# A change to a kernel

A Trainium2 kernel in Tile for eight cores. Each change is traced through the code before it is run; then its result is given, and at the end why.

## The inputs

From the reference program:

~~~python
D_MODEL = 1024
BATCH = 1
SEQ = 1024
DEPTH = 1
D_MIX = D_MODEL
MLA_HEADS = 4
MLA_NOPE = 128
MLA_ROPE = 64
MLA_QK = MLA_NOPE + MLA_ROPE
MLA_V = 128
MLA_Q_LORA = 384
MLA_KV_LORA = 256
DIFF_HEADS = 4
DIFF_DQK = 64
DIFF_DV = 2 * DIFF_DQK
IN_MLA = MLA_Q_LORA + MLA_KV_LORA + MLA_ROPE
IN_DIFF_Q = DIFF_HEADS * 2 * DIFF_DQK
IN_DIFF_V = DIFF_HEADS * DIFF_DV
IN_COLS = IN_MLA + 2 * IN_DIFF_Q + IN_DIFF_V
ROPE_THETA = 10000.0
Q_BLOCK = 128
RMS_EPS = 1e-6
PEER_HEADS = 8
PEER_NKEYS = 128
PEER_EXPERTS = PEER_NKEYS * PEER_NKEYS
PEER_DK_HALF = 128
PEER_TOPK = 16
PEER_CHUNK = 128
ADA_INIT = 0.2
kernel_name = "hybrid_mla_diffattn_peer_adaln"
_drawn_inputs = setup_float32
def setup_float32(seed: int = 0) -> dict:
    key = jax.random.key(0)
    keys = iter(jax.random.split(key, 40))
    def nrm(shape, scale):
        return jax.random.normal(next(keys), shape, jnp.float32) * scale
    def gain(shape):
        return 1.0 + nrm(shape, 0.02)
    L = DEPTH
    return {
        'x': nrm((BATCH, SEQ, D_MODEL), 1.0),
        'c': nrm((BATCH, D_MODEL), 1.0),
        'ada_w': nrm((L, D_MODEL, 6 * D_MODEL), ADA_INIT * D_MODEL ** -0.5),
        'ada_b': nrm((L, 6 * D_MODEL), 0.02),
        'norm1_g': gain((L, D_MODEL)),
        'w_in': nrm((L, D_MODEL, IN_COLS), D_MODEL ** -0.5),
        'mla_q_lat_g': gain((L, MLA_Q_LORA)),
        'mla_w_q_up': nrm((L, MLA_Q_LORA, MLA_HEADS * MLA_QK), MLA_Q_LORA ** -0.5),
        'mla_kv_lat_g': gain((L, MLA_KV_LORA)),
        'mla_w_kv_up': nrm((L, MLA_KV_LORA, MLA_HEADS * (MLA_NOPE + MLA_V)), MLA_KV_LORA ** -0.5),
        'mla_q_g': gain((L, MLA_QK)),
        'mla_k_g': gain((L, MLA_QK)),
        'diff_q_g': gain((L, DIFF_DQK)),
        'diff_k_g': gain((L, DIFF_DQK)),
        'diff_lq1': nrm((L, DIFF_DQK), 0.1),
        'diff_lk1': nrm((L, DIFF_DQK), 0.1),
        'diff_lq2': nrm((L, DIFF_DQK), 0.1),
        'diff_lk2': nrm((L, DIFF_DQK), 0.1),
        'diff_subln_g': gain((L, DIFF_DV)),
        'w_out': nrm((L, D_MIX, D_MODEL), D_MIX ** -0.5),
        'norm2_g': gain((L, D_MODEL)),
        'peer_w_q': nrm((L, D_MODEL, PEER_HEADS * 2 * PEER_DK_HALF), D_MODEL ** -0.5),
        'peer_sub_keys': nrm((L, PEER_HEADS, 2, PEER_NKEYS, PEER_DK_HALF), PEER_DK_HALF ** -0.5),
        'peer_u': nrm((L, PEER_EXPERTS, D_MODEL), D_MODEL ** -0.5),
        'peer_v': nrm((L, PEER_EXPERTS, D_MODEL), PEER_HEADS ** -0.5),
    }
def setup_float32(seed=0):
    import zlib
    import numpy as np
    out = dict(_drawn_inputs(seed))
    spreads = {}
    factors = {'ada_b': 3.459,
     'norm1_g': 8.0,
     'mla_q_lat_g': 8.0,
     'mla_w_q_up': 6.224,
     'mla_kv_lat_g': 8.0,
     'mla_w_kv_up': 3.774,
     'mla_q_g': 8.0,
     'mla_k_g': 8.0,
     'diff_q_g': 8.0,
     'diff_k_g': 8.0,
     'diff_lq1': 64.0,
     'diff_lk1': 8.0,
     'diff_lq2': 8.0,
     'diff_lk2': 4.58,
     'diff_subln_g': 59.139,
     'norm2_g': 8.0,
     'peer_u': 2.927}
    for name, (base, spread) in spreads.items():
        noise = np.random.default_rng([zlib.crc32(name.encode()), seed]).standard_normal(out[name].shape)
        drawn = base * np.exp(spread * noise) if base else spread * noise
        out[name] = __import__('jax').numpy.asarray(drawn.astype(out[name].dtype))
    for name, factor in factors.items():
        out[name] = (out[name] * factor).astype(out[name].dtype)
    return out
def setup_inputs():
    return {k: jnp.asarray(v).astype(jnp.bfloat16) for k, v in setup_float32(0).items()}
~~~

## The kernel

This version passes the check below. Parts that the changes do not touch are left out, as marked.

~~~python
import math
import numpy as np
from concourse import mybir
import concourse.bass as bass
from concourse.masks import make_identity
F32 = mybir.dt.float32
BF = mybir.dt.bfloat16
FH = mybir.dt.float16
I32 = mybir.dt.int32
U32 = mybir.dt.uint32
ALU = mybir.AluOpType
AF = mybir.ActivationFunctionType
AX = mybir.AxisListType
ET = mybir.EngineType
G = [list(range(8))]
ALLC = ("core_a", "core_b", "hbm")
EPS = 1e-6
NP_ = 8
def input_shard_spec():
    return {
        "ada_w": (None, None, ALLC),
        "ada_b": (None, ALLC),
    }
def rope_np():
    half = 32
    inv = 1.0 / (np.float32(10000.0) ** (np.arange(half, dtype=np.float32) / np.float32(half)))
    ang = np.arange(1024, dtype=np.float32)[:, None] * inv[None, :].astype(np.float32)
    return np.ascontiguousarray(np.concatenate([np.cos(ang), np.sin(ang)], axis=1).astype(np.float32))
def flag_np():
    f = np.zeros((8, 128, 4), np.float32)
    f[0:4, :, 0] = 1.0
    f[0:4, :, 2:4] = 1.0
    f[4:8, 0:64, 0] = 1.0
    f[4:8, :, 1] = 1.0
    f[4:8, 64:128, 3] = 1.0
    return np.ascontiguousarray(f.reshape(1024, 4))
def kernel(tc, ins, outs):
    nc = tc.nc
    V, S, PO, PE, SY = nc.vector, nc.scalar, nc.gpsimd, nc.tensor, nc.sync
    DI = mybir.DependencyInfo
    SYNC = DI(mybir.DependencyClass.Sync, mybir.DependencyReason.DATA)
    NOSYNC = DI(mybir.DependencyClass.NoSync, mybir.DependencyReason.DATA)
    def after(bi, other, how=SYNC):
        tc.add_manual_dep(bi.ins, other.ins.name, how, reason="order")
    chain = []
    depth = [2]
    def bulk(out, in_):
        bi = SY.dma_start(out=out, in_=in_)
        if len(chain) >= depth[0]:
            after(bi, chain[-depth[0]])
        chain.append(bi)
    def exchange(dst, src, stream=None, **kw):
        with tc.collective(replica_groups=G, shared_outs=[dst], sems=1, stream=stream) as cc:
            inc = cc.remote_dma_broadcast_einops(dst, src, remote_sem=cc.sems[0], **kw)
            cc.wait_inc(cc.sems[0], inc, acquire=[dst])
    rope_d = nc.inline_tensor(rope_np(), name="rope_tab")
    flag_d = nc.inline_tensor(flag_np(), name="flag_tab")
    with tc.sbuf_pool(name="per", bufs=1) as per, tc.psum_pool(name="psum", bufs=1) as pp, \
            tc.tile_pool(name="dram", bufs=1, space=bass.MemoryType.DRAM) as dr:
        g2_d = dr.tile([1, 1024], F32, name="g2_d")
        def big(shape, dt=F32):
            return pp.tile(shape, dt, name="big", tag="big", bufs=2)
        def us(shape, dt=F32):
            return pp.tile(shape, dt, name="us", tag="us", bufs=2)
        def sm(shape, dt=F32):
            return pp.tile(shape, dt, name="sm", tag="sm", bufs=2)
        idF = per.tile([128, 128], F32, name="idF")
        idB = per.tile([128, 128], BF, name="idB")
        idH = per.tile([128, 128], FH, name="idH")
# ... lines 70 to 72 left out
        maskB = per.tile([128, 128], BF, name="maskB")
# ... lines 74 to 76 left out
        onesB = per.tile([128, 128], BF, name="onesB")
        V.memset(onesB[:], 1.0 / 1024.0)
        onesF = per.tile([128, 128], F32, name="onesF")
        V.memset(onesF[:], 1.0)
        iotaI = per.tile([128, 128], I32, name="iotaI")
        PO.iota(iotaI[:], [[1, 128]], base=0, channel_multiplier=0)
        iotaB = per.tile([128, 128], BF, name="iotaB")
        V.tensor_copy(iotaB[:], iotaI[:])
        eT = per.tile([128, 64], F32, name="eT")
        PO.memset(eT[:], math.e)
        x2T = per.tile([128, 8, 128], F32, name="x2T")
        h2T = per.tile([128, 2, 8, 64], FH, name="h2T")
        modall = per.tile([128, 8, 6], F32, name="modall")
        prm = per.tile([128, 38], F32, name="prm")
        epsT = per.tile([128, 1], F32, name="epsT")
        V.memset(epsT[:], EPS)
        wA = per.tile([128, 8, 2240], BF, name="wA", tag="A")
        skT = per.tile([128, 16, 128], BF, name="skT")
        h2x = [per.tile([128, 8, 512 - 256 * i], FH, name=f"h2x{i}") for i in range(2)]
        mu = tc.alloc_tile_pool(name="mu", bufs=1, side="left")
        uTs = [mu.tile([128, 8, 8, 128], BF, name=f"uT{i}", tag=f"uT{i}") for i in range(2)]
        mg = tc.alloc_tile_pool(name="mg", bufs=1, side="left")
        fr = tc.alloc_tile_pool(name="front", bufs=1, side="right")
        f1 = tc.alloc_tile_pool(name="front1", bufs=1, side="left")
        if True:
            SL = 5 * 128
            snd = f1.tile([128, 8, SL], FH, name="snd")
            crow = f1.tile([8, 128], BF, name="crow")
# ... lines 105 to 107 left out
            prow = f1.tile([16, 128], BF, name="prow")
            prow0 = f1.tile([14, 128], BF, name="prow0")
            S.dma_start(out=prow0[0:6, :], in_=ins["ada_b"][0].rearrange("(b p) -> b p", p=128))
            for h in range(3):
                a_ = mg.tile([128, 8, 256], BF, name="ada", tag="ust", bufs=8)
# ... lines 113 to 115 left out
            xt = f1.tile([128, 1024], BF, name="xt")
            xo = fr.tile([128, 1024], BF, name="xo")
# ... lines 118 to 120 left out
            rope = f1.tile([128, 64], F32, name="rope")
            PO.dma_start(out=rope[:], in_=rope_d[bass.ds(pid * 128, 128), :])
            flg = fr.tile([128, 8], F32, name="flg")
# ... lines 124 to 131 left out
            gq = f1.tile([128, 4, 64], BF, name="gq")
# ... lines 133 to 135 left out
            lq = f1.tile([128, 4, 64], BF, name="lq")
# ... lines 137 to 139 left out
            wqu = f1.tile([128, 3, 768], BF, name="wqu")
            wku = f1.tile([128, 2, 1024], BF, name="wku")
# ... lines 142 to 154 left out
            sk_rows = fr.tile([128, 16, 128], BF, name="sk_rows")
# ... lines 156 to 159 left out
            silu = f1.tile([128, 8], FH, name="silu")
# ... lines 161 to 169 left out
            ab = f1.tile([128, 14], F32, name="ab")
            V.tensor_copy(ab[:], ps0[:])
            modm = fr.tile([128, 6], F32, name="modm")
# ... lines 173 to 177 left out
            st = f1.tile([128, 64], F32, name="st")
            tt = f1.tile([128, 64], F32, name="tt")
            def f4(w, tag):
                return f1.tile([128, w], F32, name="f4", tag=tag, bufs=1)
            def rsqrt(y, x, t):
                S.activation(t, x, AF.Ln, bias=epsT[:])
                return S.activation(y, t, AF.Exp, scale=-0.5)
            def weave(a, b):
                for i in range(max(len(a), len(b))):
                    for l in (a, b):
                        if i < len(l):
                            l[i]()
            xh = f1.tile([128, 1024], FH, name="xh")
# ... lines 191 to 197 left out
            def heat(n, ps=us):
                warm = ps([128, 512])
                for i in range(n):
                    PE.matmul(warm[:], lhsT=idB[:], rhs=wv[:, 0:512], start=True, stop=True)
# ... lines 202 to 205 left out
            a1 = f1.tile([128, 8], F32, name="a1")
            V.scalar_tensor_tensor(out=a1[:], in0=sc1, scalar=1.0, in1=n1g, op0=ALU.add, op1=ALU.mult)
            hT = f1.tile([128, 8, 128], FH, name="hT")
# ... lines 209 to 215 left out
            lamt = f1.tile([128, 8], F32, name="lamt")
            jk = f1.tile([128, 704], BF, name="jk")
            nlam = f1.tile([128, 1], F32, name="nlam")
            a2 = fr.tile([128, 8], F32, name="a2")
            Cg = f1.tile([128, 4, 64], FH, name="Cg")
            Sg = f1.tile([128, 4, 64], FH, name="Sg")
            gs = f1.tile([128, 4, 64], F32, name="gs")
            qkg = f1.tile([128, 1], F32, name="qkg")
# ... lines 224 to 226 left out
            def params():
                ps = sm([128, 16], BF)
                PE.transpose(ps[:], prow[:], idB[0:16, 0:16])
                V.tensor_copy(prm[:, 14:30], ps[:])
            def tables():
                ops = [lambda i=i: V.tensor_scalar(out=gs[:, i, :], in0=gq[:, i, :], scalar1=scl[i], scalar2=None,
                                                   op0=ALU.mult) for i in range(4)]
                ops += [lambda: V.tensor_mul(Cg[:, :, 0:32], gs[:, :, 0:32], cosb),
                        lambda: V.tensor_mul(Cg[:, :, 32:64], gs[:, :, 32:64], cosb),
                        lambda: V.tensor_mul(Sg[:, :, 32:64], gs[:, :, 0:32], sinb),
                        lambda: V.scalar_tensor_tensor(out=Sg[:, :, 0:32], in0=gs[:, :, 32:64], scalar=-1.0, in1=sinb,
                                                       op0=ALU.mult, op1=ALU.mult),
                        lambda: V.scalar_tensor_tensor(out=qkg[:], in0=prm[:, 28:29], scalar=192.0 ** -0.5,
                                                       in1=prm[:, 29:30], op0=ALU.mult, op1=ALU.mult)]
                return ops
            def flags_a():
                for i in range(2):
                    V.scalar_tensor_tensor(out=jk[:, 0:64], in0=lq[:, 2 * i, :], scalar=1.0, in1=lq[:, 2 * i + 1, :],
                                           op0=ALU.mult, op1=ALU.mult, accum_out=lamt[:, i:i + 1])
                S.activation(lamt[:, 2:4], lamt[:, 0:2], AF.Exp)
                V.scalar_tensor_tensor(out=a2[:], in0=sc2, scalar=1.0, in1=n2g, op0=ALU.add, op1=ALU.mult)
                V.scalar_tensor_tensor(out=flg[:, 5:6], in0=prm[:, 27:28], scalar=0.8, in1=flg[:, 1:2], op0=ALU.mult,
                                       op1=ALU.mult)
            def flags_b():
                V.tensor_sub(lamt[:, 4:5], lamt[:, 2:3], lamt[:, 3:4])
                V.tensor_add(flg[:, 5:6], flg[:, 5:6], flg[:, 2:3])
                V.tensor_scalar(out=nlam[:], in0=lamt[:, 4:5], scalar1=-1.0, scalar2=-0.2, op0=ALU.mult, op1=ALU.add)
                V.tensor_mul(flg[:, 4:5], flg[:, 1:2], nlam[:])
            def proj(dst, lo, hi):
                for k in range(8):
                    PE.matmul(dst, lhsT=hT[:, k, :], rhs=wA[:, k, lo:hi], start=(k == 0), stop=(k == 7))
            ropeo = f1.tile([128, 5, 64], FH, name="ropeo")
            dqk = f1.tile([128, 16, 64], FH, name="dqk")
            pe = f1.tile([128, 5, 64], FH, name="pe")
            def do_rope(out, xin, n, ci, eng):
                tg = "rmv" if eng is V else "rm"
                m1 = f1.tile([128, 512], FH, name="rm", tag=tg, bufs=4)
                m2 = f1.tile([128, 512], FH, name="rm", tag=tg, bufs=4)
# ... lines 265 to 273 left out
            def diff_proj(w):
                pD = us([128, 512])
                proj(pD[:], 704 + 512 * w, 1216 + 512 * w)
                return pD
            sds = {}
            def diff_sq(w, pD):
                sd = f1.tile([128, 512], F32, name="sd", tag="sd", bufs=2)
                S.activation(sd[:], pD[:], AF.Square, scale=1.0 / 8.0)
                sds[w] = sd
            def diff_red(w):
                a = 20 + 8 * w
                V.tensor_reduce(out=st[:, a:a + 8], in_=sds[w][:].rearrange("p (h d) -> p h d", h=8), axis=AX.X, op=ALU.add)
            def diff_scale(w, pD):
                a = 48 + 8 * w
                xd = f1.tile([128, 512], FH, name="xd", tag="xd", bufs=2)
                xdv = xd[:].rearrange("p (h d) -> p h d", h=8)
                V.tensor_tensor(out=xdv, in0=pD[:].rearrange("p (h d) -> p h d", h=8),
                                in1=st[:, a:a + 8].unsqueeze(2).to_broadcast([128, 8, 64]), op=ALU.mult)
                return xdv
# ... lines 293 to 305 left out
            xT = fr.tile([128, 8, 128], BF, name="xT")
            skv_ = skT[:].rearrange("p s (a k) -> p k s a", k=16)
            ut = {}
            def load_u(i):
                bulk(ut[i][:], u_v[:, 2 * i:2 * i + 2, :])
            def fill_u(e, eng):
                t = ut[e // 2]
                pu = us([128, 8, 128], BF)
                for b in range(8):
                    PE.transpose(pu[:, b, :], t[:, e % 2, b * 128:(b + 1) * 128], idB[:])
                if eng is V:
                    V.tensor_copy(uTs[e // 8][:, :, e % 8, :], pu[:])
                else:
                    S.copy(uTs[e // 8][:, :, e % 8, :], pu[:])
            def fill_x():
                pxt = big([128, 8, 128], BF)
                for b in range(8):
                    PE.transpose(pxt[:, b, :], xo[:, b * 128:(b + 1) * 128], idB[:])
                S.copy(xT[:], pxt[:])
            def fill_sk(g_, eng):
                pk = us([128, 8, 128], BF)
                for b in range(8):
                    PE.transpose(pk[:, b, :], sk_rows[:, 8 * g_ + b, :], idB[:])
                (V.tensor_copy if eng is V else S.copy)(skv_[:, 8 * g_:8 * g_ + 8, :, :],
                                                        pk[:].rearrange("p k (s a) -> p k s a", s=16))
            for i in range(8):
                ut[i] = mg.tile([128, 2, 1024], BF, name="ust", tag="ust", bufs=8)
# ... lines 333 to 335 left out
            rcv = fr.tile([128, 8, SL], FH, name="rcv")
            if True:
# ... lines 338 to 349 left out
                lat = f1.tile([128, 640], FH, name="lat")
                latT = f1.tile([128, 5, 128], FH, name="latT")
# ... lines 352 to 393 left out
                qn = f1.tile([128, 4, 128], FH, name="qn")
                kn = f1.tile([128, 4, 128], FH, name="kn")
# ... lines 396 to 447 left out
        ga0 = [mg.tile([128, 4, 4, 8, 16], BF, name="ga", tag="ust", bufs=8) for _ in range(4)]
        ga1 = [mg.tile([128, 8, 2, 8, 16], BF, name="ga", tag="ust", bufs=8) for _ in range(2)]
        ring = [mg.tile([128, 2, 1024], BF, name="ring", tag="ust", bufs=8) for _ in range(2)]
        tk = tc.alloc_tile_pool(name="tk", bufs=1, side="left", reuse_waits="tile")
        at = tc.alloc_tile_pool(name="attn", bufs=1, side="right", reuse_waits="tile")
        if True:
            w_out = at.tile([128, 8, 1024], BF, name="w_out")
# ... lines 455 to 457 left out
            wq = per.tile([128, 8, 2048], BF, name="wq", tag="A")
# ... lines 459 to 461 left out
            q0m = at.tile([128, 8, 128], FH, name="q0m")
            q1m = at.tile([128, 8, 128], FH, name="q1m")
            def qmask(lo):
                eng = PO if lo else V
                for qm, rm_ in ((q0m, rowm), (q1m, row2)):
                    eng.tensor_scalar(out=qm[:, lo:lo + 4, :], in0=rcv[:, lo:lo + 4, 0:128], scalar1=rm_, scalar2=None,
                                      op0=ALU.mult)
            def bd(ap, w=64):
                return ap.unsqueeze(2).to_broadcast([128, 8, w])
            class Tile_:
                pass
            def S_(qi, ws=(0, 1), o_=None):
                nk = qi + 1
                n = nk * 128
                if o_ is None:
                    o_ = Tile_()
                    o_.qi, o_.n = qi, n
                    o_.sg = at.tile([128, 16], F32, name="sg", tag="sg", bufs=4)
# ... lines 480 to 501 left out
            def M_(o_, w=None):
                sa, n = o_.sg, o_.n
                if w is None:
                    V.tensor_reduce(out=sa[:, 0:2], in_=o_.bt[:, :, 0:n], axis=AX.X, op=ALU.max, negate=True)
                else:
                    V.tensor_reduce(out=sa[:, w:w + 1], in_=o_.St[w], axis=AX.X, op=ALU.max, negate=True)
            def E_(o_, ws=(0, 1)):
                if ws[0] == 0:
                    o_.P = at.tile([128, 2, 1024], BF, name="P", tag="P", bufs=2)
                for w in ws:
                    S.activation(o_.P[:, w, 0:o_.n], o_.St[w], AF.Exp, bias=o_.sg[:, w:w + 1],
                                 accum_out=o_.sg[:, 2 + w:3 + w])
            def D_(o_):
                sa = o_.sg
                V.reciprocal(sa[:, 4:6], sa[:, 2:4])
                V.scalar_tensor_tensor(out=sa[:, 6:7], in0=sa[:, 2:3], scalar=nlamh, in1=sa[:, 5:6],
                                       op0=ALU.mult, op1=ALU.mult)
                o_.dg = at.tile([128, 128], BF, name="dg", tag="dg", bufs=2)
                V.tensor_scalar(out=o_.dg[:], in0=idB[:], scalar1=sa[:, 6:7], scalar2=None, op0=ALU.mult)
            def PT_(o_):
                nk = o_.qi + 1
                o_.PT = at.tile([128, 8, 128], BF, name="PT", tag="PT", bufs=2)
                for c0 in range(0, nk, 4):
                    c1 = min(c0 + 4, nk)
                    pt = sm([128, 4, 128])
                    for kb in range(c0, c1):
                        PE.matmul(pt[:, kb - c0, :], lhsT=o_.P[:, 0, kb * 128:(kb + 1) * 128], rhs=idB[:],
                                  start=True, stop=False)
                        PE.matmul(pt[:, kb - c0, :], lhsT=o_.P[:, 1, kb * 128:(kb + 1) * 128], rhs=o_.dg[:],
                                  start=False, stop=True)
                    S.copy(o_.PT[:, c0:c1, :], pt[:, 0:c1 - c0, :])
            def V_(oa, ob_, ps=sm):
                po = ps([128, 2, 128])
                pr = at.tile([128, 8], F32, name="pr", tag="pr", bufs=2)
                of = at.tile([128, 2, 128], F32, name="of", tag="of", bufs=2)
# ... lines 537 to 543 left out
                jo = at.tile([128, 2, 128], BF, name="ob", tag="ob", bufs=2)
# ... lines 545 to 548 left out
            def N_(vr):
                pr = vr[0]
                rsqrt(pr[:, 2:4], pr[:, 0:2], pr[:, 6:8])
            def R1_(vr):
                pr, of, q0 = vr
                V.tensor_scalar(out=pr[:, 4:6], in0=pr[:, 2:4], scalar1=fdiff, scalar2=fmla, op0=ALU.mult, op1=ALU.add)
                ob = at.tile([128, 2, 128], BF, name="ob", tag="ob", bufs=2)
                V.tensor_tensor(out=ob[:], in0=of[:], in1=pr[:, 4:6].unsqueeze(2).to_broadcast([128, 2, 128]),
                                op=ALU.mult)
                return ob, q0
            def R2_(obr, snd2):
                ob, q0 = obr
                pot = sm([128, 2, 128], BF)
                for i in range(2):
                    PE.transpose(pot[:, 1 - i, :], ob[:, i, :], idB[:])
                a = 2 * (q0 % 4)
                return V.tensor_scalar(out=snd2[:, a:a + 4, :].rearrange("p s t -> p (s t)"),
                                in0=pot[:].rearrange("p s t -> p (s t)"), scalar1=gcol, scalar2=None, op0=ALU.mult)
            def mix(snd2):
                mixT = at.tile([128, 8, 64], BF, name="mixT", tag="mixT", bufs=1)
                exchange(mixT[:], snd2[:], rearrange="R p S f -> S p R f")
                return mixT
            rs = {}
            def res1(h, mixT):
                x2v = x2T[:, :, 64 * h:64 * h + 64]
                t1 = rs["t1"] = at.tile([128, 8, 64], F32, name="t1", tag="t1")
                sqb = rs["sqb"] = at.tile([128, 8, 64], BF, name="sqb", tag="sqb")
# ... lines 576 to 586 left out
            def res2(h):
# ... lines 588 to 592 left out
                nw = at.tile([128, 3, 64], F32, name="nw", tag="nw")
                rsqrt(nw[:, 1, :], pss[:], nw[:, 0, :])
                t2 = at.tile([128, 8, 64], F32, name="t2", tag="t2")
# ... lines 596 to 599 left out
                else:
                    hs = at.tile([128, 8, 32], FH, name="hs")
# ... lines 602 to 604 left out
                return hb
            def u_tile(hf, e, fn):
                h2v = h2x[hf][:].rearrange("p r (b t) -> p r b t", b=8)
                pu = us([128, 512])
                for k in range(8):
                    PE.matmul(pu[:], lhsT=uTs[e // 8][:, k, e % 8, :], rhs=h2v[:, :, k, :], start=(k == 0), stop=(k == 7))
                src = pu[:].rearrange("q (r p t) -> q r p t", r=8, p=4)
                S.activation(ga0[e // 4][:, e % 4].rearrange("q p r t -> q r p t"), src, fn)
            def u_pair(i):
                h2v = h2x[1][:].rearrange("p r (b t) -> p r b t", b=8)
                pu = us([128, 2, 256])
                for e in range(2):
                    for k in range(8):
                        PE.matmul(pu[:, e, :], lhsT=uTs[i // 4][:, k, (2 * i + e) % 8, :], rhs=h2v[:, :, k, :], start=(k == 0), stop=(k == 7))
                for e in range(2):
                    S.activation(ga1[i // 4][:, (2 * i + e) % 8].rearrange("q p r t -> q r p t"),
                                 pu[:, e, :].rearrange("q (r p t) -> q r p t", r=8, p=2), AF.Gelu)
            def gelu_fix(i):
                gv = ga0[i][:].rearrange("q e p r t -> q (e p r t)")
                S.activation(gv, gv, AF.Gelu)
            lTs = []
            keys = {}
            def tkA(h):
                qT = tk.tile([128, 16, 64], FH, name="qT", tag="qT", bufs=1)
                pq = big([128, 16, 64])
                for hp in range(16):
                    for k in range(8):
                        PE.matmul(pq[:, hp, :], lhsT=wq[:, k, hp * 128:(hp + 1) * 128], rhs=h2T[:, h, k, :],
                                  start=(k == 0), stop=(k == 7))
                S.copy(qT[:], pq[:])
                keys[h] = qT
            def tkB(h):
                qT = keys[h]
                v16 = tk.tile([128, 8, 16], F32, name="v16", tag="v16")
# ... lines 639 to 644 left out
                key = tk.tile([128, 8, 128], F32, name="key", tag="x2k")
# ... lines 646 to 648 left out
                for j in range(0, 8, 2):
                    yield
                    kt = tk.tile([128, 2, 128], F32, name="kt", tag="kt")
# ... lines 652 to 659 left out
                ii = tk.tile([128, 4, 2, 16], I32, name="ii", tag="ii")
# ... lines 661 to 664 left out
                cand = tk.tile([128, 4, 50], F32, name="cand", tag="cand")
                eid = tk.tile([128, 4, 50], I32, name="eid", tag="eid")
# ... lines 667 to 679 left out
                mx = tk.tile([128, 4], F32, name="mx", tag="mx")
                V.tensor_scalar(out=mx[:], in0=cand[:, :, 0], scalar1=2.0 ** -6, scalar2=None, op0=ALU.add)
                pk_ = tk.tile([128, 4, 50], F32, name="pk_", tag="pk_")
# ... lines 683 to 687 left out
                pick = tk.tile([128, 4, 16], F32, name="pick", tag="pick")
                kt = tk.tile([128, 4, 50], F32, name="kt2", tag="kt")
# ... lines 690 to 696 left out
                if h == 1:
                    eidx = tk.tile([128, 64], I32, name="eidx")
                    V.tensor_scalar(out=eidx[:], in0=pki, scalar1=16383, scalar2=None, op0=ALU.bitwise_and)
                    idx = tk.tile([128, 32], I32, name="idx")
# ... lines 701 to 705 left out
                tmpi = tk.tile([128, 3, 64], I32, name="tmpi", tag="tmpi")
# ... lines 707 to 710 left out
                lst = tk.tile([128, 3, 64], F32, name="lst", tag="eid")
                V.tensor_copy(lst[:, 0:2, :], tmpi[:, 0:2, :])
                keys[h] = (tmpi, lst)
            def tkB2(h, eng):
                tmpi, lst = keys[h]
                pex = tk.tile([128, 4, 16], F32, name="pex", tag="pex")
# ... lines 717 to 722 left out
                zz = tk.tile([128, 8], F32, name="zz", tag="zz")
                if h == 1:
                    den = tk.tile([128, 4, 16], F32, name="den", tag="cand")
# ... lines 726 to 733 left out
                if h == 1:
                    gk = keys["gk"] = tk.tile([128, 32], F32, name="gk")
# ... lines 736 to 739 left out
            def tkC(h):
                lst = keys[h]
                plt = sm([128, 3, 64])
                for i in range(3):
                    for hh in range(2):
                        r_ = slice(64 * hh, 64 * hh + 64)
                        PE.transpose(plt[r_, i, :], lst[r_, i, :], idF[r_, r_])
                lT = tk.tile([128, 3, 64], BF, name="lT", tag="lT", bufs=2)
                V.tensor_copy(lT[:], plt[:])
                lTs.append(lT)
            def run(g, n=1):
                for _ in range(n):
                    next(g, None)
            ID, GE = AF.Identity, AF.Gelu
            with tc.manual_schedule(engines={ET.PE, ET.DVE, ET.Activation}):
                snA = at.tile([128, 8, 64], BF, name="snd2", tag="snd2", bufs=2)
                snB = at.tile([128, 8, 64], BF, name="snd2", tag="snd2", bufs=2)
# ... lines 757 to 884 left out
        if True:
            bk = tc.alloc_tile_pool(name="back", bufs=1, side="right", reuse_waits="tile")
            Grs = []
            cur = {}
            iotaT = bk.tile([128, 128, 8], BF, name="iotaT")
            PO.tensor_copy(iotaT[:], iotaB[:].unsqueeze(2).to_broadcast([128, 128, 8]))
            def row(h, g, i):
                return lTs[h][:, i:i + 1, 8 * g:8 * g + 8].to_broadcast([128, 128, 8])
            def gE(h, g):
                Ah = bk.tile([128, 128, 8], BF, name="Ah", tag="Ah", bufs=2)
                Bh = bk.tile([128, 128, 8], BF, name="Bh", tag="Bh", bufs=2)
                V.tensor_tensor(out=Ah[:], in0=iotaT[:], in1=row(h, g, 0), op=ALU.is_equal)
                V.tensor_tensor(out=Bh[:], in0=iotaT[:], in1=row(h, g, 1), op=ALU.is_equal)
                cur[h, g] = Ah, Bh
            def gM(h, g):
                Ah = cur[h, g][0]
                V.tensor_tensor(out=Ah[:], in0=Ah[:], in1=row(h, g, 2), op=ALU.mult)
            def gD(h, g):
                gE(h, g)
                gM(h, g)
            def gP(h, g):
                if g % 2 == 0:
                    cur["Gs"] = bk.tile([128, 8, 16, 16], BF, name="Gs", tag="Gs", bufs=2)
                Gs = cur["Gs"]
                Gsv = Gs[:].rearrange("p s i t -> p t (s i)")
                Ah, Bh = cur.pop((h, g))
                for c in range(2):
                    pg = sm([128, 4, 128])
                    for q in range(4):
                        PE.matmul(pg[:, q, :], lhsT=Bh[:, :, 4 * c + q], rhs=Ah[:, :, 4 * c + q], start=True, stop=True)
                    o = 8 * (g % 2) + 4 * c
                    S.copy(Gsv[:, o:o + 4, :], pg[:])
                if g % 2 == 1:
                    Gr = bk.tile([128, 8, 256], BF, name="Gr", tag="Gr", bufs=4)
                    exchange(Gr[:], Gs[:].rearrange("p s i t -> p s (i t)"), stream="g", rearrange="R p S f -> S p R f")
                    Grs.append(Gr)
            RING = 6
            acc = bk.tile([128, 32], F32, name="acc")
            hrow = bk.tile([128, 1024], FH, name="hrow")
            ugs = {}
            dk = [0]
            h4 = bk.tile([128, 8, 128], FH, name="h4", tag="pd", bufs=3)
            PO.tensor_copy(h4[:].rearrange("p b (c t) -> p b c t", c=4),
                           h2T[:, 1, :, 32:64].unsqueeze(2).to_broadcast([128, 8, 4, 32]))
            def mk_hrow():
                ph = big([128, 8, 128])
                for b in range(8):
                    PE.matmul(ph[:, b, :], lhsT=h4[:, b, :], rhs=idH[:],
                              start=True, stop=True)
                S.copy(hrow[:], ph[:].rearrange("p b d -> p (b d)"))
            def gath(k):
                ug = ugs[k] = bk.tile([128, 1024], BF, name="ug", tag="ug", bufs=RING)
                PO.indirect_dma_start(ug[:], None, ins["peer_u"][0],
                                      bass.IndirectOffsetOnAxis(ap=keys["idx"][:, k:k + 1].bitcast(U32), axis=0))
            def dots(n):
                for _ in range(n):
                    k = dk[0]
                    if k == 32:
                        return
                    pd = bk.tile([128, 1024], BF, name="pd", tag="pd", bufs=3)
                    if k % 6 == 5:
                        V.scalar_tensor_tensor(out=pd[:], in0=ugs.pop(k)[:], scalar=1.0, in1=hrow[:], op0=ALU.mult,
                                               op1=ALU.mult, accum_out=acc[:, k:k + 1])
                    else:
                        V.tensor_tensor(out=pd[:], in0=ugs.pop(k)[:], in1=hrow[:], op=ALU.mult)
                        S.activation(pd[:], pd[:], AF.Copy, accum_out=acc[:, k:k + 1])
                    if k + RING < 32:
                        gath(k + RING)
                    dk[0] += 1
            m32 = bk.tile([128, 32], BF, name="m32")
# ... lines 955 to 957 left out
            def coefs():
                gl = bk.tile([128, 32], F32, name="gl")
                cf = bk.tile([128, 32], BF, name="cf")
                S.activation(gl[:], acc[:], AF.Gelu)
                V.tensor_tensor(out=cf[:], in0=keys["gk"][:], in1=gl[:], op=ALU.mult)
                dg = keys["dg"] = bk.tile([128, 32, 32], BF, name="dg", tag="pd", bufs=3)
                V.tensor_tensor(out=dg[:], in0=m32[:].unsqueeze(1).to_broadcast([128, 32, 32]),
                                in1=cf[:].unsqueeze(2).to_broadcast([128, 32, 32]), op=ALU.mult)
            vgs = {}
            VRING = 12
            def vslot(k):
                k = k % VRING
                return ring[k // 2][:, k % 2, :] if k < 4 else vgs[0][:, k - 4, :]
            nv = [0]
            ck = [0]
            def vgath(n):
                for _ in range(n):
                    k = nv[0]
                    if k == 32 or k >= ck[0] + VRING:
                        return
                    if k == 4:
                        vgs[0] = mu.tile([128, VRING - 4, 1024], BF, name="vg", tag="uT1")
                    PO.indirect_dma_start(vslot(k), None, ins["peer_v"][0],
                                          bass.IndirectOffsetOnAxis(ap=keys["idx"][:, k:k + 1].bitcast(U32), axis=0))
                    nv[0] += 1
            def sv(n):
                if ck[0] == 0:
                    keys["pq"] = sm([128, 256])
                for _ in range(n):
                    k = ck[0]
                    for j in range(4):
                        PE.matmul(keys["pq"][32 * j:32 * j + 32, :], lhsT=keys["dg"][:, k, :],
                                  rhs=vslot(k)[:, 256 * j:256 * j + 256], start=(k == 0), stop=(k == 31))
                    ck[0] += 1
            g2q = bk.tile([128, 256], F32, name="g2q")
            for j in range(4):
                SY.dma_start(out=g2q[32 * j:32 * j + 32, :],
                             in_=g2_d[0:1, 256 * j:256 * j + 256].to_broadcast([32, 256]))
            def load_x2q():
                x2q = keys["x2q"] = bk.tile([128, 256], F32, name="x2q")
                for j in range(4):
                    S.dma_start(out=x2q[32 * j:32 * j + 32, :], in_=cur["x2k"][96:128, 256 * j:256 * j + 256])
            def sfin():
                pq, x2q = keys["pq"], keys["x2q"]
                yq = bk.tile([128, 512], F32, name="yq", tag="pd", bufs=3)[:, 0:256]
                yb = bk.tile([128, 1024], BF, name="yb", tag="ys", bufs=2)[:, 0:256]
                oq = bk.tile([128, 8, 256], BF, name="oq", tag="Gr", bufs=4)
                V.tensor_tensor(out=yq, in0=pq[:], in1=g2q[:], op=ALU.mult)
                V.tensor_tensor(out=yb, in0=yq, in1=x2q[:], op=ALU.add)
                exchange(oq[:], yb, stream="g", repeat="R p f -> S p R f")
                oqv = outs[0][0][512:1024, :].rearrange("(r u t) (j f) -> u j t r f", r=8, u=2, j=4)
                for j in range(4):
                    (SY if j % 2 else S).dma_start(out=oqv[1, j], in_=oq[32 * j:32 * j + 32, :, :])
            g2b = bk.tile([128, 8, 128], F32, name="g2b")
            g2f = g2b[:].rearrange("p b d -> p (b d)")
            SY.dma_start(out=g2f, in_=g2_d[0:1, :].to_broadcast([128, 1024]))
            def prep_x2():
                x2p = big([128, 8, 128])
                for b in range(8):
                    PE.transpose(x2p[:, b, :], x2T[:, b, :], idF[:])
                x2k = cur["x2k"] = tk.tile([128, 1024], F32, name="x2k", tag="x2k")
                S.copy(x2k[:], x2p[:].rearrange("p b d -> p (b d)"))
            vS_ = []
            def load_v():
                vS = per.tile([128, 16, 1024], BF, name="vS", tag="A")
                v_v = ins["peer_v"][0, bass.ds(spid * 2048, 2048), :].rearrange("(n p) d -> p n d", p=128)
                for i in range(8):
                    bulk(vS[:, 2 * i:2 * i + 2, :], v_v[:, 2 * i:2 * i + 2, :])
                vS_.append(vS)
            vt = {}
            out_v = outs[0][0].rearrange("(h r p q) d -> h p q r d", h=2, r=8, p=4)
            def vpre(p):
                Gv = Grs[p][:].rearrange("p r (e t) -> p e r t", e=16)
                for i, g_ in enumerate(ga1 if p > 3 else ga0):
                    n = 8 if p > 3 else 4
                    gap = g_[:, :, p % 4, :, :]
                    V.tensor_tensor(out=gap, in0=gap, in1=Gv[:, n * i:n * i + n, :, :], op=ALU.mult)
                py = [big([128, 512]), us([128, 512])]
                ys = bk.tile([128, 1024], BF, name="ys", tag="ys", bufs=2)
                vt[p] = [py, ys]
            def vmm(p, hf, e0, e1):
                py = vt[p][0]
                for e in range(e0, e1):
                    ga = ga1[e // 8][:, e % 8, p - 4] if p > 3 else ga0[e // 4][:, e % 4, p]
                    PE.matmul(py[hf][:], lhsT=ga,
                              rhs=vS_[0][:, e, hf * 512:(hf + 1) * 512], start=(e == 0), stop=(e == 15))
            def vys(p, hf):
                py, ys = vt[p][:2]
                V.tensor_tensor(out=ys[:, hf * 512:(hf + 1) * 512], in0=py[hf][:],
                                in1=g2f[:, hf * 512:(hf + 1) * 512], op=ALU.mult)
            def vrs(p, c0, wid):
                if c0 == 0:
                    yr = bk.tile([16, 1024], BF, name="yr", tag="yr", bufs=3)
                    vt[p].append(yr)
                ys, yr = vt[p][1:3]
                ysv, yrv = ys[:, c0:c0 + wid], yr[:, c0:c0 + wid]
                with tc.collective(replica_groups=G, shared_outs=[yrv], shared_ins=[ysv], sems=1, stream=f"rs{(p + c0 // 512) % 2}") as cc:
                    inc = cc.remote_dma_broadcast_einops(yrv, ysv, remote_sem=cc.sems[0],
                                                         reduce="R (S q) f -> S q f", op=ALU.add)
                    cc.wait_inc(cc.sems[0], inc, acquire=[yrv], acquire_for_writing=[ysv])
            def vfin(p, c0, wid):
                yr = vt[p][2]
                yrv = yr[:, c0:c0 + wid]
                if c0 == 0 and p == 0:
                    cur["oa"] = mu.tile([64, 8192], BF, name="oa", tag="uT0")
                oa = cur["oa"][32 * (p % 2):32 * (p % 2) + 16, :]
                for c in range(c0, c0 + wid, 512):
                    x2r = bk.tile([16, 512], F32, name="x2r", tag="ug", bufs=RING)
                    S.dma_start(out=x2r[:], in_=cur["x2k"][16 * p:16 * p + 16, c:c + 512])
                    V.tensor_add(yr[:, c:c + 512], yr[:, c:c + 512], x2r[:])
                oav = oa[:, 8 * c0:8 * c0 + 8 * wid].rearrange("q (r f) -> q r f", r=8)
                exchange(oav, yrv, stream=f"ag{(p + c0 // 512) % 2}", repeat="R p f -> S p R f")
                SY.dma_start(out=out_v[p // 4, p % 4][:, :, c0:c0 + wid], in_=oav)
            with tc.manual_schedule(engines={ET.PE, ET.DVE, ET.Activation, ET.Pool}):
                gD(0, 0)
                tkA(1)
                load_v()
                gD(0, 1)
                u_tile(0, 12, GE)
                gB = tkB(1)
# ... lines 1078 to 1117 left out
                run(gX)
                gP(0, 7)
                vpre(1)
                run(gX)
                dots(1)
                fin = {(3, 0): (0,), (3, 1): (1,), (4, 0): (2,), (4, 1): (3,), (5, 1): (4,)}
                def seq(*fs):
                    def f():
                        for a in fs:
                            a[0](*a[1:])
                    return f
                todo = {(0, 0, 1): seq((tkC, 1)), (1, 0, 0): seq((gD, 1, 0)), (1, 1, 0): seq((gP, 1, 0)),
                        (1, 1, 1): seq((gD, 1, 1)), (2, 0, 1): seq((gP, 1, 1)),
                        (2, 1, 3): seq((prep_x2,), (load_x2q,)), (3, 0, 1): seq((coefs,)),
                        (3, 0, 2): seq((gD, 1, 2)), (3, 1, 0): seq((gD, 1, 3)), (3, 1, 1): seq((gP, 1, 2)),
                        (3, 1, 3): seq((gP, 1, 3))}
                pre = {(1, 0, 2): 2, (2, 0, 2): 3, (3, 0, 3): 4, (4, 1, 1): 5}
                for p in range(6):
                    for hf in range(2):
                        for q in range(4):
                            vmm(p, hf, 4 * q, 4 * q + 4)
                            dots(1)
                            if dk[0] > 31 - RING:
                                vgath(2)
                            if (p, hf, q) > (3, 0, 3):
                                sv(1)
                            if (p, hf, q) in todo:
                                todo[p, hf, q]()
                            if (p, hf, q) in pre:
                                vpre(pre[p, hf, q])
                        vys(p, hf)
                        if p == 5:
                            vrs(p, 512 * hf, 512)
                        for f_ in fin.get((p, hf), ()):
                            vfin(f_, 0, 1024)
                    if p < 5:
                        vrs(p, 0, 1024)
                sv(32 - ck[0])
                vfin(5, 0, 512)
                sfin()
                vfin(5, 512, 512)
        bk.release()
        tk.release()
        mg.release()
        mu.release()
~~~

## The check

Each version is built for the chip and then run in the instruction-level simulator with its race detector on. The run must end, and the outputs must be finite and agree with the reference within bounds. A version can fail by a data race, a semaphore race, a deadlock, NaN or inf, wrong values, a read of memory that it has not written, or a refusal by the build. The simulator fills memory that was never written with NaN and refuses most reads of bytes that still belong to an earlier tile. Tile gives a tile its slot at its first write; tiles of one tag take their slots in the order in which the code first writes them, while other ready work may be reordered; a deadlock over slots is found when the kernel is built. The race detector takes semaphore waits and drains, with what follows from them, as order. Queue order serves between TensorE's matmuls and transposes, except in the row-tile case below; on another engine it does not order a compute instruction's write after an earlier compute instruction's read, whatever the distance. It also counts as data races, when nothing orders them, two engines on one PSUM bank and 32-partition quadrant, reads included; two matmuls from different row tiles of one tiling mode into one bank and quadrant; and two Pool instructions in which different Q7 cores both read or both write the same 16 partitions, the cores being counted from each operand's start partition. A wait on an engine's compute instruction covers its earlier compute instructions. Most reads of SBUF or PSUM bytes last written under another tensor's name are refused, padding included.

## Change 1, to the kernel above

~~~diff
--- before.py
+++ after.py
@@ -744,9 +744,11 @@
                     for hh in range(2):
                         r_ = slice(64 * hh, 64 * hh + 64)
                         PE.transpose(plt[r_, i, :], lst[r_, i, :], idF[r_, r_])
-                lT = tk.tile([128, 3, 64], BF, name="lT", tag="lT", bufs=2)
-                V.tensor_copy(lT[:], plt[:])
-                lTs.append(lT)
+                lT = tk.tile([128, 64], BF, name="lT", tag="lT", bufs=2)
+                lF = tk.tile([128, 3, 64], F32, name="lF", tag="lF", bufs=2)
+                V.tensor_copy(lT[:], plt[:, 1, :])
+                V.tensor_copy(lF[:], plt[:])
+                lTs.append((lT, lF))
             def run(g, n=1):
                 for _ in range(n):
                     next(g, None)
@@ -888,20 +890,16 @@
             cur = {}
             iotaT = bk.tile([128, 128, 8], BF, name="iotaT")
             PO.tensor_copy(iotaT[:], iotaB[:].unsqueeze(2).to_broadcast([128, 128, 8]))
-            def row(h, g, i):
-                return lTs[h][:, i:i + 1, 8 * g:8 * g + 8].to_broadcast([128, 128, 8])
-            def gE(h, g):
-                Ah = bk.tile([128, 128, 8], BF, name="Ah", tag="Ah", bufs=2)
+            def gD(h, g):
+                Ah = bk.tile([128, 8, 128], BF, name="Ah", tag="Ah", bufs=2)
                 Bh = bk.tile([128, 128, 8], BF, name="Bh", tag="Bh", bufs=2)
-                V.tensor_tensor(out=Ah[:], in0=iotaT[:], in1=row(h, g, 0), op=ALU.is_equal)
-                V.tensor_tensor(out=Bh[:], in0=iotaT[:], in1=row(h, g, 1), op=ALU.is_equal)
+                lT, lF = lTs[h]
+                for t in range(8):
+                    V.tensor_scalar(out=Ah[:, t, :], in0=iotaB[:], scalar1=lF[:, 0, 8 * g + t:8 * g + t + 1],
+                                    scalar2=lF[:, 2, 8 * g + t:8 * g + t + 1], op0=ALU.is_equal, op1=ALU.mult)
+                V.tensor_tensor(out=Bh[:], in0=iotaT[:], in1=lT[:].unsqueeze(1)[:, :, 8 * g:8 * g + 8].to_broadcast([128, 128, 8]),
+                                op=ALU.is_equal)
                 cur[h, g] = Ah, Bh
-            def gM(h, g):
-                Ah = cur[h, g][0]
-                V.tensor_tensor(out=Ah[:], in0=Ah[:], in1=row(h, g, 2), op=ALU.mult)
-            def gD(h, g):
-                gE(h, g)
-                gM(h, g)
             def gP(h, g):
                 if g % 2 == 0:
                     cur["Gs"] = bk.tile([128, 8, 16, 16], BF, name="Gs", tag="Gs", bufs=2)
@@ -911,7 +909,7 @@
                 for c in range(2):
                     pg = sm([128, 4, 128])
                     for q in range(4):
-                        PE.matmul(pg[:, q, :], lhsT=Bh[:, :, 4 * c + q], rhs=Ah[:, :, 4 * c + q], start=True, stop=True)
+                        PE.matmul(pg[:, q, :], lhsT=Bh[:, :, 4 * c + q], rhs=Ah[:, 4 * c + q, :], start=True, stop=True)
                     o = 8 * (g % 2) + 4 * c
                     S.copy(Gsv[:, o:o + 4, :], pg[:])
                 if g % 2 == 1:
@@ -950,6 +948,8 @@
                         S.activation(pd[:], pd[:], AF.Copy, accum_out=acc[:, k:k + 1])
                     if k + RING < 32:
                         gath(k + RING)
+                    if k % 3 == 2 and (k < 12 or k > 15):
+                        vgath(1)
                     dk[0] += 1
             m32 = bk.tile([128, 32], BF, name="m32")
             V.tensor_copy(m32[0:32, :], idB[0:32, 0:32])
@@ -964,10 +964,12 @@
                 V.tensor_tensor(out=dg[:], in0=m32[:].unsqueeze(1).to_broadcast([128, 32, 32]),
                                 in1=cf[:].unsqueeze(2).to_broadcast([128, 32, 32]), op=ALU.mult)
             vgs = {}
-            VRING = 12
+            VRING = 16
             def vslot(k):
                 k = k % VRING
-                return ring[k // 2][:, k % 2, :] if k < 4 else vgs[0][:, k - 4, :]
+                if k < 4:
+                    return ring[k // 2][:, k % 2, :]
+                return vgs[0][:, k - 4, :] if k < 12 else vgs[k][:]
             nv = [0]
             ck = [0]
             def vgath(n):
@@ -975,8 +977,10 @@
                     k = nv[0]
                     if k == 32 or k >= ck[0] + VRING:
                         return
+                    if 12 <= k < 16:
+                        vgs[k] = bk.tile([128, 1024], BF, name="ug", tag="ug", bufs=RING)
                     if k == 4:
-                        vgs[0] = mu.tile([128, VRING - 4, 1024], BF, name="vg", tag="uT1")
+                        vgs[0] = mu.tile([128, 8, 1024], BF, name="vg", tag="uT1")
                     PO.indirect_dma_start(vslot(k), None, ins["peer_v"][0],
                                           bass.IndirectOffsetOnAxis(ap=keys["idx"][:, k:k + 1].bitcast(U32), axis=0))
                     nv[0] += 1
@@ -996,7 +1000,7 @@
             def load_x2q():
                 x2q = keys["x2q"] = bk.tile([128, 256], F32, name="x2q")
                 for j in range(4):
-                    S.dma_start(out=x2q[32 * j:32 * j + 32, :], in_=cur["x2k"][96:128, 256 * j:256 * j + 256])
+                    SY.dma_start(out=x2q[32 * j:32 * j + 32, :], in_=cur["x2k"][96:128, 256 * j:256 * j + 256])
             def sfin():
                 pq, x2q = keys["pq"], keys["x2q"]
                 yq = bk.tile([128, 512], F32, name="yq", tag="pd", bufs=3)[:, 0:256]
@@ -1055,19 +1059,23 @@
                     inc = cc.remote_dma_broadcast_einops(yrv, ysv, remote_sem=cc.sems[0],
                                                          reduce="R (S q) f -> S q f", op=ALU.add)
                     cc.wait_inc(cc.sems[0], inc, acquire=[yrv], acquire_for_writing=[ysv])
-            def vfin(p, c0, wid):
+            def vadd(p, c0, wid):
                 yr = vt[p][2]
-                yrv = yr[:, c0:c0 + wid]
+                for c in range(c0, c0 + wid, 512):
+                    x2r = bk.tile([16, 512], F32, name="x2r", tag="x2r", bufs=2)
+                    S.dma_start(out=x2r[:], in_=cur["x2k"][16 * p:16 * p + 16, c:c + 512])
+                    V.tensor_add(yr[:, c:c + 512], yr[:, c:c + 512], x2r[:])
+            def vag(p, c0, wid):
+                yrv = vt[p][2][:, c0:c0 + wid]
                 if c0 == 0 and p == 0:
                     cur["oa"] = mu.tile([64, 8192], BF, name="oa", tag="uT0")
                 oa = cur["oa"][32 * (p % 2):32 * (p % 2) + 16, :]
-                for c in range(c0, c0 + wid, 512):
-                    x2r = bk.tile([16, 512], F32, name="x2r", tag="ug", bufs=RING)
-                    S.dma_start(out=x2r[:], in_=cur["x2k"][16 * p:16 * p + 16, c:c + 512])
-                    V.tensor_add(yr[:, c:c + 512], yr[:, c:c + 512], x2r[:])
                 oav = oa[:, 8 * c0:8 * c0 + 8 * wid].rearrange("q (r f) -> q r f", r=8)
                 exchange(oav, yrv, stream=f"ag{(p + c0 // 512) % 2}", repeat="R p f -> S p R f")
                 SY.dma_start(out=out_v[p // 4, p % 4][:, :, c0:c0 + wid], in_=oav)
+            def vfin(p, c0, wid):
+                vadd(p, c0, wid)
+                vag(p, c0, wid)
             with tc.manual_schedule(engines={ET.PE, ET.DVE, ET.Activation, ET.Pool}):
                 gD(0, 0)
                 tkA(1)
@@ -1120,7 +1128,6 @@
                 vpre(1)
                 run(gX)
                 dots(1)
-                fin = {(3, 0): (0,), (3, 1): (1,), (4, 0): (2,), (4, 1): (3,), (5, 1): (4,)}
                 def seq(*fs):
                     def f():
                         for a in fs:
@@ -1128,19 +1135,25 @@
                     return f
                 todo = {(0, 0, 1): seq((tkC, 1)), (1, 0, 0): seq((gD, 1, 0)), (1, 1, 0): seq((gP, 1, 0)),
                         (1, 1, 1): seq((gD, 1, 1)), (2, 0, 1): seq((gP, 1, 1)),
-                        (2, 1, 3): seq((prep_x2,), (load_x2q,)), (3, 0, 1): seq((coefs,)),
+                        (3, 0, 1): seq((coefs,), (prep_x2,), (load_x2q,)),
                         (3, 0, 2): seq((gD, 1, 2)), (3, 1, 0): seq((gD, 1, 3)), (3, 1, 1): seq((gP, 1, 2)),
-                        (3, 1, 3): seq((gP, 1, 3))}
+                        (3, 1, 2): seq((vadd, 0, 0, 1024)), (3, 1, 3): seq((gP, 1, 3), (vag, 0, 0, 1024)),
+                        (4, 0, 1): seq((vadd, 1, 0, 1024)), (4, 0, 2): seq((vag, 1, 0, 1024)),
+                        (4, 1, 0): seq((vadd, 2, 0, 1024)), (4, 1, 2): seq((vag, 2, 0, 1024)),
+                        (5, 0, 0): seq((vadd, 3, 0, 1024)), (5, 0, 2): seq((vag, 3, 0, 1024)),
+                        (5, 1, 1): seq((vadd, 4, 0, 1024)), (5, 1, 2): seq((vag, 4, 0, 1024))}
                 pre = {(1, 0, 2): 2, (2, 0, 2): 3, (3, 0, 3): 4, (4, 1, 1): 5}
                 for p in range(6):
                     for hf in range(2):
                         for q in range(4):
                             vmm(p, hf, 4 * q, 4 * q + 4)
                             dots(1)
-                            if dk[0] > 31 - RING:
+                            if dk[0] == 32:
                                 vgath(2)
                             if (p, hf, q) > (3, 0, 3):
                                 sv(1)
+                            if p and (hf, q) == (0, 0):
+                                vrs(p - 1, 0, 1024)
                             if (p, hf, q) in todo:
                                 todo[p, hf, q]()
                             if (p, hf, q) in pre:
@@ -1148,11 +1161,9 @@
                         vys(p, hf)
                         if p == 5:
                             vrs(p, 512 * hf, 512)
-                        for f_ in fin.get((p, hf), ()):
-                            vfin(f_, 0, 1024)
-                    if p < 5:
-                        vrs(p, 0, 1024)
-                sv(32 - ck[0])
+                while ck[0] < 32:
+                    sv(1)
+                    vgath(2)
                 vfin(5, 0, 512)
                 sfin()
                 vfin(5, 512, 512)
~~~

### Trace

1. Hunks in order.
- tkC: tile `lT` becomes [128,64] bf16; new `lF` [128,3,64] F32, tag lF, bufs 2; both written by V from `plt`; `lTs` holds pairs.
- gD: replaces gE, gM, row; `Ah` becomes [128,8,128], written by eight tensor_scalar ops; `Bh` unchanged in shape.
- gP: rhs is `Ah[:, 4 * c + q, :]`.
- dots: some vgath(1) calls between gathers.
- VRING 12 to 16; slots 12 to 15 are tiles of tag ug; vg stays [128,8,1024].
- load_x2q: queue S to SY.
- vfin split into vadd and vag; `x2r` gets its own tag, bufs 2.
- Schedule: prep_x2 and load_x2q later, vrs(p-1) at (p,0,0), vadd/vag in todo, tail loop for sv.

2. tkC. Are both new tiles written before use? `V.tensor_copy(lT[:], plt[:, 1, :])` and `V.tensor_copy(lF[:], plt[:])` fill every byte; both inputs are one PSUM operand each, legal for VectorE. Row 1 in lT is what Bh used before.

3. gD operands. For t = 0..7, `iotaB` is bf16 [128,128], and scalar1 and scalar2 are [128,1] F32 pointers into lF, sharing a dtype as the Trainium skill requires in its Vector engine scalar-operand pages. Result is (iota == row0) * row2, the same value as gE then gM. All start at partition 0, so the quadrants match. `lT[:].unsqueeze(1)[:, :, 8g:8g+8]` is [128,1,8], broadcast to [128,128,8], matching iotaT. For g = 7 columns 56..63 are within 64. gP reads Ah by token in the new layout: c=1, q=3 gives index 7. Values close. Whether left-out calls use gE or gM cannot be told; nothing rests on it.

4. V gather order. vgath(1) runs at k = 2,5,8,11,17,20,23,26,29, giving nv = 9. Index k=4 is the fifth, at dots k=17; it takes tag uT1, whose last readers are the u matmuls. No u_pair or u_tile occurs in the printed loop, so if k=17 falls there, PE has them earlier in its order. Where k=17 falls depends partly on left-out dots calls. The coefs call at (3,0,1) reads all of acc after 26 trips, so at least 6 dots precede the loop; with 6, k=17 is (1,0,3).

5. Slots of tag ug. Gather 31 is issued by dots k=25. The V tiles 12..15 come after nv reaches 12, only once dk is 32, so they are tiles 33 to 36 of the tag and replace gathers 26..29, already consumed. No later ug tile exists since x2r left the tag. Could the long-lived V tiles starve something? No one requests a slot after them.

6. V ring. First sv at (3,1,0) has ck=0. `k >= ck[0] + VRING` keeps 16 ahead: index 16 rewrites slot 0 only once ck is 1, and Tile orders that WAR against the matmuls. The loop does 20 sv trips, then `while ck[0] < 32` does 12 more. nv stays ahead: 16 by ck=1, 32 by ck=16. All slots are written before they are read.

7. Reduce and gather buffers. yr has 3: vrs(3) at (4,0,0) reuses yr0, whose vag is at (3,1,3); vrs(4) at (5,0,0) reuses yr1, vag at (4,0,2); vrs(5) reuses yr2, vag at (4,1,2). No cycle. vadd(0) at (3,1,2) reads x2k, written by prep_x2 at (3,0,1). PSUM tag big: p2, p3, x2p, p4 in write order; x2p takes p2's slot after vys(2,0), p4 takes a slot that x2p or p3 has freed. That ordering closes.

8. Space in the back phase. x2r formerly shared ug's six slots; now it is 2 x 2048 = 4096 new bytes per partition. Is there room? Added up at 32-byte padding.
- per: constants 3072; x2T 4096; h2T 2048; modall 192; prm 160; epsT 32; tag A 35840; skT 4096; h2x 12288. Sum 61824.
- mu: two 16384 = 32768. mg: eight 4096 = 32768. Running 127360.
- tk before: qT 2048, v16 512, x2k 4096, kt 1024, ii 512, cand 800, eid 800, mx 32, pk_ 800, pick 256, eidx 256, idx 128, tmpi 768, pex 256, zz 32, gk 128, lT 768. Sum 13216.
- bk before: iotaT 2048, Ah and Bh 8192, Gs 8192, Gr 16384, acc 128, hrow 2048, pd 6144, ug 12288, m32 64, gl 128, cf 64, g2q 1024, x2q 1024, ys 4096, g2b 4096, yr 6144. Sum 72064.
Total before: 212640.

9. The limit: the Trainium skill's SBUF page gives 224 KiB less 16 KiB descriptor scratch, about 208 KiB = 212992 bytes. The earlier kernel fits with 352 to spare, which agrees with its passing and with its many shared tags. These pools are live together: bk is opened while tk, mg and mu are held until the last releases.

10. After the change: lT 768 to 256 (-512), lF 2 x 768 (+1536), x2r +4096. Net +5120, total 217760, over 212992 by 4768. Does anything shrink? Ah, Bh, ug, vg and ring keep their sizes; gE and gM held no tiles. Left-out allocations could only add. The remaining doubt is whether the real usable figure exceeds the page's approximate 208 KiB.

11. Weighing. Values, ring indices and buffer rotation close on printed lines. The deciding item is the printed allocations exceeding the usable SBUF by 4768 bytes, met at build before any run. The forecast is a build refusal for lack of space; should the allocator have more room than the page's figure, the version would probably pass, with the early uT1 reuse by the fifth V gather its riskiest access.

Verdict before the run: the build refuses it (chance of passing: 42 in 100).

### Result

The version was refused by the build.

~~~text
ValueError: Not enough space for pool "back" with 74.375 kb per partition, max_allocated=0 in MemoryType.SB. There was 69.5625 kb per partition left
Pool allocated at kernel.py:974
~~~

## Trying a fix

Step 10 of the trace found this fault. Its additions make pool "back" exactly 76160 bytes, the message's 74.375 kb; 69.5625 kb is 71232 bytes left. The shortfall is 4928, not 4768, so likely 160 more bytes lie in left-out lines.

~~~diff
--- before.py
+++ after.py
@@ -745,6 +745,6 @@
                         r_ = slice(64 * hh, 64 * hh + 64)
                         PE.transpose(plt[r_, i, :], lst[r_, i, :], idF[r_, r_])
-                lT = tk.tile([128, 64], BF, name="lT", tag="lT", bufs=2)
-                lF = tk.tile([128, 3, 64], F32, name="lF", tag="lF", bufs=2)
+                lT = tk.tile([128, 64], BF, name="lT", tag="lT", bufs=1)
+                lF = tk.tile([128, 3, 64], F32, name="lF", tag="lF", bufs=1)
                 V.tensor_copy(lT[:], plt[:, 1, :])
                 V.tensor_copy(lF[:], plt[:])
@@ -1063,5 +1063,5 @@
                 yr = vt[p][2]
                 for c in range(c0, c0 + wid, 512):
-                    x2r = bk.tile([16, 512], F32, name="x2r", tag="x2r", bufs=2)
+                    x2r = bk.tile([16, 512], F32, name="x2r", tag="pd", bufs=3)
                     S.dma_start(out=x2r[:], in_=cur["x2k"][16 * p:16 * p + 16, c:c + 512])
                     V.tensor_add(yr[:, c:c + 512], yr[:, c:c + 512], x2r[:])
~~~

Tag pd takes x2r at its own 2048 bytes, so "back" falls to 72064; single lT and lF slots raise the space to 72128, leaving 64. After coefs, dg holds one pd slot and two serve x2r. The new lists come after gP(0,7), hence after the last half-0 gD. Risks are the thin margin and a hidden fault in the early V gathers, whose wait on uT1 rests partly on left-out lines. Chance of passing: 77 in 100.

The patched version was refused by the build.

~~~text
(Matmult: I-1684)Source Kernel "test_kernel:timed_kernel"File "kernel.py",line 746 [INTERNAL_ERROR] [NCC_IBIR151] PSUM partition on transpose matrix multiplication outputs must be 0, got partition 64 instead! - Please open a support ticket at https:/issues/new. You may also be able to obtain more information using the 'XLA_IR_DEBUG' and 'XLA_HLO_DEBUG' environment variables.
~~~

### A second try, on top of the first

The space refusal is gone; a fault now shows. Line 746 is the PE.transpose in tkC. For hh = 1 its output is plt[64:128, i, :], and NCC_IBIR151 wants a transpose output at partition 0, not 64. The base version holds the same line and builds, so the code does not prove the trigger; likely it is the one change around plt, the float32 copy into lF of a float32 transpose. A repair can supply the second half at partitions 64 to 127 without transpose mode. An ordinary matmul against the identity does that, and sv already writes from partition 96. With bfloat16 operands and a float32 output it cannot be a transpose, which keeps its input dtype. Indices up to 127 are exact, and the base rounded the weights to bfloat16 too.

~~~diff
--- before.py
+++ after.py
@@ -741,8 +741,10 @@
                 lst = keys[h]
                 plt = sm([128, 3, 64])
+                lb = tk.tile([128, 3, 64], BF, name="lb", tag="tmpi")
+                V.tensor_copy(lb[:], lst[:])
                 for i in range(3):
                     for hh in range(2):
                         r_ = slice(64 * hh, 64 * hh + 64)
-                        PE.transpose(plt[r_, i, :], lst[r_, i, :], idF[r_, r_])
+                        PE.matmul(plt[r_, i, :], lhsT=lb[r_, i, :], rhs=idB[r_, r_], start=True, stop=True)
                 lT = tk.tile([128, 64], BF, name="lT", tag="lT", bufs=1)
                 lF = tk.tile([128, 3, 64], F32, name="lF", tag="lF", bufs=1)
~~~

No transpose then writes above partition 0 at this site. The two row tiles write different quadrants, and nothing accumulates between the matmuls. The bfloat16 copy needs 384 bytes and shares tmpi's 768-byte slot, so the 64 spare bytes stay. New risks are a left-out reader of tmpi after tkC, and a race or early-gather fault that the build refusals have hidden so far. Chance of passing: 72 in 100.

The patched version passed the check.

The run confirms the space saved and the matmul form; the patched version was not run on a chip. It cures the refusals. It gives up the second `lT` and `lF` slots, the float32 weights and `x2r`'s own tag.

"the one change around plt" is false: `lT` changed too, and the first try set `bufs=1`. Its trigger, and "160 more bytes lie in left-out lines", are guesses. `lF`'s unread row 1 could be dropped.

## Why change 1 failed

Rule (the sharing of slots by tag is documented, the need to fit is the first message's): a pool reserves, for each tag, `bufs` times its largest tile, and its request must fit in what the other live pools leave. Before the change `x2r` borrowed one of `ug`'s six slots and cost nothing, and `lT` was the only list tile, which left 192 bytes spare.

Second rule (from the build's message): the build can refuse a transpose whose output does not start at PSUM partition 0. An ordinary matmul may start at another quadrant, as `sv` does. The base version builds with the same transpose, so when the build applies this rule is not shown.

On a chip. The build refuses this version, so no program exists and nothing reaches a chip.

The trace in hindsight. The forecast was right. Steps 8 to 10 decided it: the sum for "back", 72064 plus 4096, equals the message's request exactly.

Step 9, "with 352 to spare": the message implies 192, since 71232 plus 1024 less 72064 is 192.

Step 10, "over 212992 by 4768", which step 11 repeats: the real shortfall is 4928. Both miss by the same 160 bytes, which the printed tiles do not account for; where they sit is not shown.

The closing doubt, that the allocator might have more room than 208 KiB, is settled as far as this build needs: only 71232 bytes were left for "back". The allocator's total is not shown.

Step 2 checked the copies out of `plt` and not the transposes into it, which the second refusal named. Whether change 1 alone would meet that refusal, or only together with the first try's edits, is not shown. The early `uT1` reuse that step 11 calls the riskiest access raised nothing in the patched version.

Part of step 4 rests on left-out `dots` calls, and step 3 leaves any left-out `gE` or `gM` call open. Its "nothing rests on it" is false, since such a call would name a function that no longer exists and stop the build. The patched version lacks both functions too, has the same left-out lines and passed, so there is no such call.

Step 10's "gE and gM held no tiles" is false of `gE`, which allocated `Ah` and `Bh`. The sum is not affected, because `gD` now allocates both under the same tags, sizes and `bufs`.

To carry over. When a change to a nearly full kernel gives a tile its own tag instead of sharing one, adds a tile to a pool, or raises the `bufs` or the largest tile of a tag, add up `bufs` times the largest tile over the tags of every live pool in bytes, and compare the growth with the space that was spare.
